# Initialisation of the routing tables for the short sample tile in the expert-routing stage

A Trainium2 kernel in raw Bass, reviewed for correctness before it was run.

## The reference

~~~python
import jax, jax.numpy as jnp
from jax import lax
import numpy as np
D_MODEL = 1024
BATCH = 1
SEQ = 512
DEPTH = 1
DEC_BATCH = 8
DEC_SEQ = 1
PAST_LEN = 1024
PAGE_SIZE = 128
HEAD_DIM = 64
HEADS_PER_GROUP = 4
ATTN_GROUPS = ((128, 1), (512, 4), (2048, 16))
N_GROUPS = 3
N_ATTN_HEADS = HEADS_PER_GROUP * N_GROUPS
ATTN_WIDTH = N_ATTN_HEADS * HEAD_DIM
ATTN_OUT_WIDTH = HEADS_PER_GROUP * HEAD_DIM
BAND_BLOCK = 128
CONV_WIDTH = D_MODEL // 2
CONV_K = 3
N_EXPERT_GROUPS = 4
EXPERTS_PER_GROUP = 8
N_EXPERTS = N_EXPERT_GROUPS * EXPERTS_PER_GROUP
TOP_K_IN_GROUP = 2
EXPERT_FF = D_MODEL // 4
IN_COLS = 3 * ATTN_WIDTH + 3 * CONV_WIDTH + 2 * D_MODEL
RMS_EPS = 1e-6
kernel_name = 'hybrid_dilated_shortconv_hmoe_step'
def _rmsnorm(x, g):
    x32 = x.astype(jnp.float32)
    y = x32 * lax.rsqrt(jnp.mean(x32 * x32, axis=-1, keepdims=True) + RMS_EPS)
    return (y * g.astype(jnp.float32)).astype(x.dtype)
def _alibi_slopes():
    i = jnp.arange(1, N_ATTN_HEADS + 1, dtype=jnp.float32)
    return (2.0 ** (-8.0 * i / N_ATTN_HEADS)).reshape(N_GROUPS, HEADS_PER_GROUP)
def _dilated_band_attention(q, k, v, slopes, window, dilation):
    b, s, h, dh = q.shape
    n_back = window // dilation
    sub_len = s // dilation
    nblk = -(-sub_len // BAND_BLOCK)
    pad_len = nblk * BAND_BLOCK - sub_len
    def blocks(a):
        a = a.astype(jnp.float32).reshape(b, sub_len, dilation, h, dh)
        a = jnp.pad(a, ((0, 0), (0, pad_len), (0, 0), (0, 0), (0, 0)))
        return a.reshape(b, nblk, BAND_BLOCK, dilation, h, dh)
    def band(a):
        a = jnp.pad(blocks(a), ((0, 0), (1, 0), (0, 0), (0, 0), (0, 0), (0, 0)))
        return jnp.concatenate([a[:, :-1], a[:, 1:]], axis=2)
    qb, kb, vb = blocks(q), band(k), band(v)
    qi = jnp.arange(BAND_BLOCK)
    ki = jnp.arange(2 * BAND_BLOCK) - BAND_BLOCK
    delta = qi[:, None] - ki[None, :]
    key_idx = jnp.arange(nblk)[:, None] * BAND_BLOCK + ki[None, :]
    mask = ((delta >= 0) & (delta <= n_back))[None] & (key_idx >= 0)[:, None, :]
    bias = -slopes[:, None, None] * (delta * dilation).astype(jnp.float32)[None]
    sc = jnp.einsum('bnqrhd,bnkrhd->bnrhqk', qb, kb) * (dh ** -0.5) + bias[None, None, None]
    sc = jnp.where(mask[None, :, None, None], sc, -jnp.inf)
    m = jnp.max(sc, axis=-1, keepdims=True)
    e = jnp.exp(sc - m)
    den = jnp.sum(e, axis=-1, keepdims=True)
    o = jnp.einsum('bnrhqk,bnkrhd->bnqrhd', e / den, vb)
    o = o.reshape(b, nblk * BAND_BLOCK, dilation, h, dh)[:, :sub_len].reshape(b, s, h, dh)
    lse = (m + jnp.log(den))[..., 0].transpose(0, 1, 4, 2, 3)
    lse = lse.reshape(b, nblk * BAND_BLOCK, dilation, h)[:, :sub_len].reshape(b, s, h)
    return o, lse
def _dilated_cached_attention(q, k_new, v_new, kv_buf, slopes, window, dilation):
    buf_len = kv_buf.shape[1]
    t = q.shape[1]
    dh = q.shape[-1]
    offs = dilation * jnp.arange(window // dilation + 1)
    rows = buf_len + jnp.arange(t)[:, None] - offs[None, :]
    valid = rows >= 0
    rows = jnp.maximum(rows, 0)
    k_ext = jnp.concatenate([kv_buf[:, :, 0], k_new], axis=1).astype(jnp.float32)
    v_ext = jnp.concatenate([kv_buf[:, :, 1], v_new], axis=1).astype(jnp.float32)
    kg = k_ext[:, rows]
    vg = v_ext[:, rows]
    sc = (jnp.einsum('bthd,btjhd->bhtj', q.astype(jnp.float32), kg) * (dh ** -0.5)
          - slopes[:, None, None] * offs.astype(jnp.float32)[None, None, :])
    sc = jnp.where(valid[None, None], sc, -jnp.inf)
    m = jnp.max(sc, axis=-1, keepdims=True)
    e = jnp.exp(sc - m)
    den = jnp.sum(e, axis=-1, keepdims=True)
    o = jnp.einsum('bhtj,btjhd->bthd', e / den, vg)
    lse = (m + jnp.log(den))[..., 0].transpose(0, 2, 1)
    return o, lse
def _mix_groups(outs, lses, dtype):
    alpha = jax.nn.softmax(jnp.stack(lses, axis=-1), axis=-1)
    o = jnp.einsum('bthg,bthgd->bthd', alpha, jnp.stack(outs, axis=3))
    return o.reshape(o.shape[0], o.shape[1], ATTN_OUT_WIDTH).astype(dtype)
def _causal_conv(u, prefix, conv_w):
    t = u.shape[1]
    ext = jnp.concatenate([prefix, u], axis=1)
    y = sum(conv_w[j] * ext[:, j:j + t] for j in range(CONV_K))
    return y, ext[:, t:]
def _hier_moe(h, w_rg, b_rg, w_re, b_re, w_gate_e, w_up_e, w_down_e):
    bsz, t, _ = h.shape
    lg = (h @ w_rg).astype(jnp.float32) + b_rg.astype(jnp.float32)
    pg = jax.nn.softmax(lg, axis=-1)
    gidx = jnp.argmax(lg, axis=-1)
    p_top = jnp.take_along_axis(pg, gidx[..., None], axis=-1)
    le = ((h @ w_re).astype(jnp.float32) + b_re.astype(jnp.float32)).reshape(bsz, t, N_EXPERT_GROUPS, EXPERTS_PER_GROUP)
    le_sel = jnp.take_along_axis(le, gidx[..., None, None], axis=2)[..., 0, :]
    top_v, top_i = lax.top_k(le_sel, TOP_K_IN_GROUP)
    w_top = jax.nn.softmax(top_v, axis=-1) * p_top
    inner = jnp.einsum('btk,btke->bte', w_top, jax.nn.one_hot(top_i, EXPERTS_PER_GROUP, dtype=jnp.float32))
    combine = jax.nn.one_hot(gidx, N_EXPERT_GROUPS, dtype=jnp.float32)[..., :, None] * inner[..., None, :]
    combine = combine.reshape(bsz, t, N_EXPERTS).astype(h.dtype)
    a = jnp.einsum('btd,edf->btef', h, w_gate_e)
    b = jnp.einsum('btd,edf->btef', h, w_up_e)
    return jnp.einsum('btef,efd->btd', jax.nn.silu(a) * b * combine[..., None], w_down_e)
def _front(x, c, g_mix, w_ada, b_ada, w_in):
    mod = (jax.nn.silu(c) @ w_ada + b_ada)[:, None, :]
    shift1, scale1, gate1, shift2, scale2, gate2 = jnp.split(mod, 6, axis=-1)
    h = _rmsnorm(x, g_mix) * (1 + scale1) + shift1
    aw, cw = ATTN_WIDTH, CONV_WIDTH
    pts = [aw, 2 * aw, 3 * aw, 3 * aw + cw, 3 * aw + 2 * cw, 3 * aw + 3 * cw, 3 * aw + 3 * cw + D_MODEL]
    q, k, v, b_gate, c_gate, u_in, gate_a, gate_b = jnp.split(h @ w_in, pts, axis=-1)
    bsz, t = x.shape[:2]
    q, k, v = (z.reshape(bsz, t, N_GROUPS, HEADS_PER_GROUP, HEAD_DIM) for z in (q, k, v))
    return (q, k, v), c_gate * u_in, b_gate, gate_a, gate_b, (gate1, shift2, scale2, gate2)
def _back(x, mods, o_attn, o_conv, gate_a, gate_b, w_pa, w_pb, w_o, g_ffn,
          w_rg, b_rg, w_re, b_re, w_gate_e, w_up_e, w_down_e):
    gate1, shift2, scale2, gate2 = mods
    merged = jax.nn.sigmoid(gate_a) * (o_attn @ w_pa) + jax.nn.sigmoid(gate_b) * (o_conv @ w_pb)
    x = x + gate1 * (merged @ w_o)
    h = _rmsnorm(x, g_ffn) * (1 + scale2) + shift2
    return x + gate2 * _hier_moe(h, w_rg, b_rg, w_re, b_re, w_gate_e, w_up_e, w_down_e)
def _prompt_layer(x, c, lw):
    g_mix, w_ada, b_ada, w_in, conv_w, *back = lw
    (q, k, v), u, b_gate, gate_a, gate_b, mods = _front(x, c, g_mix, w_ada, b_ada, w_in)
    slopes = _alibi_slopes()
    s = x.shape[1]
    outs, lses, kv_rows = [], [], []
    for g, (window, dilation) in enumerate(ATTN_GROUPS):
        o, lse = _dilated_band_attention(q[:, :, g], k[:, :, g], v[:, :, g], slopes[g], window, dilation)
        outs.append(o)
        lses.append(lse)
        kv_rows.append(jnp.stack([k[:, :, g], v[:, :, g]], axis=2)[:, s - min(window, s):])
    o_attn = _mix_groups(outs, lses, x.dtype)
    y_conv, conv_state = _causal_conv(u, jnp.zeros_like(u[:, :CONV_K - 1]), conv_w)
    y = _back(x, mods, o_attn, b_gate * y_conv, gate_a, gate_b, *back)
    return y, (*kv_rows, conv_state)
def _sample_layer(x, c, kv_bufs, conv_buf, lw):
    g_mix, w_ada, b_ada, w_in, conv_w, *back = lw
    (q, k, v), u, b_gate, gate_a, gate_b, mods = _front(x, c, g_mix, w_ada, b_ada, w_in)
    slopes = _alibi_slopes()
    outs, lses, kv_rows = [], [], []
    for g, ((window, dilation), kv_buf) in enumerate(zip(ATTN_GROUPS, kv_bufs)):
        o, lse = _dilated_cached_attention(q[:, :, g], k[:, :, g], v[:, :, g], kv_buf, slopes[g], window, dilation)
        outs.append(o)
        lses.append(lse)
        kv_rows.append(jnp.stack([k[:, :, g], v[:, :, g]], axis=2))
    o_attn = _mix_groups(outs, lses, x.dtype)
    y_conv, conv_state = _causal_conv(u, conv_buf, conv_w)
    y = _back(x, mods, o_attn, b_gate * y_conv, gate_a, gate_b, *back)
    return y, (*kv_rows, conv_state)
def setup_inputs(seed: int = 0) -> dict:
    key = jax.random.key(seed)
    ks = jax.random.split(key, 28)
    def nrm(k, shape, scale):
        return scale * jax.random.normal(k, shape, jnp.float32)
    def kv_shape(window):
        return (DEPTH, DEC_BATCH, min(window, PAST_LEN), 2, HEADS_PER_GROUP, HEAD_DIM)
    return {
        'x_prompt': nrm(ks[0], (BATCH, SEQ, D_MODEL), 1.0),
        'x_sample': nrm(ks[1], (DEC_BATCH, DEC_SEQ, D_MODEL), 1.0),
        'cache_kv_w128': nrm(ks[2], kv_shape(ATTN_GROUPS[0][0]), 1.0),
        'cache_kv_w512': nrm(ks[3], kv_shape(ATTN_GROUPS[1][0]), 1.0),
        'cache_kv_w2048': nrm(ks[4], kv_shape(ATTN_GROUPS[2][0]), 1.0),
        'cache_conv': nrm(ks[5], (DEPTH, DEC_BATCH, CONV_K - 1, CONV_WIDTH), 1.0),
        'c_prompt': nrm(ks[6], (BATCH, D_MODEL), 1.0),
        'c_sample': nrm(ks[7], (DEC_BATCH, D_MODEL), 1.0),
        'g_mix': 1.0 + nrm(ks[8], (DEPTH, D_MODEL), 0.02),
        'w_ada': nrm(ks[9], (DEPTH, D_MODEL, 6 * D_MODEL), 0.5 * D_MODEL ** -0.5),
        'b_ada': nrm(ks[10], (DEPTH, 6 * D_MODEL), 0.02),
        'w_in': nrm(ks[11], (DEPTH, D_MODEL, IN_COLS), D_MODEL ** -0.5),
        'conv_w': nrm(ks[12], (DEPTH, CONV_K, CONV_WIDTH), CONV_K ** -0.5),
        'w_pa': nrm(ks[13], (DEPTH, ATTN_OUT_WIDTH, D_MODEL), ATTN_OUT_WIDTH ** -0.5),
        'w_pb': nrm(ks[14], (DEPTH, CONV_WIDTH, D_MODEL), CONV_WIDTH ** -0.5),
        'w_o': nrm(ks[15], (DEPTH, D_MODEL, D_MODEL), D_MODEL ** -0.5),
        'g_ffn': 1.0 + nrm(ks[16], (DEPTH, D_MODEL), 0.02),
        'w_router_group': nrm(ks[17], (DEPTH, D_MODEL, N_EXPERT_GROUPS), D_MODEL ** -0.5),
        'b_router_group': nrm(ks[18], (DEPTH, N_EXPERT_GROUPS), 0.01),
        'w_router_expert': nrm(ks[19], (DEPTH, D_MODEL, N_EXPERTS), D_MODEL ** -0.5),
        'b_router_expert': nrm(ks[20], (DEPTH, N_EXPERTS), 0.01),
        'w_gate_e': nrm(ks[21], (DEPTH, N_EXPERTS, D_MODEL, EXPERT_FF), D_MODEL ** -0.5),
        'w_up_e': nrm(ks[22], (DEPTH, N_EXPERTS, D_MODEL, EXPERT_FF), D_MODEL ** -0.5),
        'w_down_e': nrm(ks[23], (DEPTH, N_EXPERTS, EXPERT_FF, D_MODEL), EXPERT_FF ** -0.5),
        'g_final': 1.0 + nrm(ks[24], (D_MODEL,), 0.02),
    }
def reference(x_prompt, x_sample, cache_kv_w128, cache_kv_w512, cache_kv_w2048, cache_conv,
              c_prompt, c_sample, g_mix, w_ada, b_ada, w_in, conv_w, w_pa, w_pb, w_o, g_ffn,
              w_router_group, b_router_group, w_router_expert, b_router_expert,
              w_gate_e, w_up_e, w_down_e, g_final):
    xp, xs = x_prompt, x_sample
    st_p, st_s = [], []
    for l in range(DEPTH):
        lw = (g_mix[l], w_ada[l], b_ada[l], w_in[l], conv_w[l], w_pa[l], w_pb[l], w_o[l], g_ffn[l],
              w_router_group[l], b_router_group[l], w_router_expert[l], b_router_expert[l],
              w_gate_e[l], w_up_e[l], w_down_e[l])
        xp, sp = _prompt_layer(xp, c_prompt, lw)
        xs, ss = _sample_layer(xs, c_sample, (cache_kv_w128[l], cache_kv_w512[l], cache_kv_w2048[l]),
                               cache_conv[l], lw)
        st_p.append(sp)
        st_s.append(ss)
    y_prompt = _rmsnorm(xp, g_final)
    y_sample = _rmsnorm(xs, g_final)
    p_kv128, p_kv512, p_kv2048, p_conv = (jnp.stack(z) for z in zip(*st_p))
    s_kv128, s_kv512, s_kv2048, s_conv = (jnp.stack(z) for z in zip(*st_s))
    return (y_prompt, y_sample, p_kv128, p_kv512, p_kv2048, p_conv, s_kv128, s_kv512, s_kv2048, s_conv)
_drawn_inputs = setup_inputs
def setup_inputs(seed=0):
    import zlib
    import numpy as np
    out = dict(_drawn_inputs(seed))
    spreads = {}
    factors = {'cache_kv_w128': 4.087,
     'cache_kv_w512': 2.921,
     'g_ffn': 4.638,
     'b_router_group': 8.0,
     'b_router_expert': 8.0,
     'g_final': 2.814}
    for name, (base, spread) in spreads.items():
        noise = np.random.default_rng([zlib.crc32(name.encode()), seed]).standard_normal(out[name].shape)
        drawn = base * np.exp(spread * noise) if base else spread * noise
        out[name] = __import__('jax').numpy.asarray(drawn.astype(out[name].dtype))
    for name, factor in factors.items():
        out[name] = (out[name] * factor).astype(out[name].dtype)
    return out
~~~

## The kernel before

This version read memory that it had not written, or went out of bounds:

~~~text
RuntimeError: Attempt to read data for sbuf tensor arena_b (id: 9) accessed memory that's partially uninitialized
~~~

Parts that the change does not touch are left out, as marked.

~~~python
from contextlib import ExitStack
import numpy as np
import concourse.bass as bass
from concourse import mybir
F32 = mybir.dt.float32
F32R = mybir.dt.float32r
I32 = mybir.dt.int32
U32 = mybir.dt.uint32
ALU = mybir.AluOpType
ACT = mybir.ActivationFunctionType
AX = mybir.AxisListType
P = 128
D = 1024
KD = D // P
TP = 512
TS = 8
T = TP + TS
NB = TP // P
HALF = T // 2
G, H, DH = 3, 4, 64
AW = G * H * DH
OW = H * DH
CW = D // 2
CF = CW // P
DIL = (1, 4, 16)
WIN = (128, 512, 2048)
PAST = 1024
SLOPE = (2.0 ** (-8.0 * np.arange(1, G * H + 1) / (G * H))).reshape(G, H)
NG, EG = 4, 8
NE = NG * EG
FF = D // 4
FE = FF // P
EPS = 1e-6
SCALE = DH ** -0.5
BIG = 1e30
SKIP = 4096.0
R = 64
RBITS = R.bit_length() - 1
OVER = 2 * T // (R + 1)
NTILE = NE + OVER
KEYS = tuple(min(w // d, (PAST if w > PAST else w) // d) for w, d in zip(WIN, DIL))
# ... lines 42 to 44 left out
AT = AW // P
ORDER = ([("v", V0 + f, f) for f in range(AT)] + [("k", K0 + f, f) for f in range(AT)]
# ... lines 47 to 50 left out
NQKV = 3 * AT
NCONV = NQKV + 3 * CF
NEARLY = NCONV + 4
TURNED = (2, 4, 5, 7)
WRING = 2
UNITS = [(b, h) for b in range(NB) for h in range(H)]
ERING = 5
EUN = 4
AHEAD = EUN
# ... lines 60 to 65 left out
def hybrid_step(nc, x_prompt, x_sample, kv0, kv1, kv2, cache_conv, c_prompt, c_sample, g_mix, w_ada, b_ada, w_in,
# ... lines 67 to 69 left out
    with ctx:
        ctx.enter_context(nc.allow_non_contiguous_dma(reason="small vectors"))
        def sem(name):
            return ctx.enter_context(nc.semaphore(name))
# ... lines 74 to 79 left out
        with nc.sbuf_tensor("w_parts", [P, 2, 2, KD, P], F32R) as w_parts, \
                nc.sbuf_tensor("h_parts", [P, 2, KD, T], F32R) as h_parts:
            pass
        near = layout["X"]
        arena = ctx.enter_context(nc.sbuf_tensor("arena", [P, near], F32))
        arena_b = ctx.enter_context(nc.sbuf_tensor("arena_b", [P, at - near], F32))
# ... lines 86 to 141 left out
        EW = 6 * D
# ... lines 143 to 198 left out
        NV = 40
# ... lines 200 to 202 left out
        iota_g = etake(NE)
        v_top = cube(etake(5 * 8), 5)
        g_top = cube(etake(5 * 8), 5)
        g_ix = etake(8).bitcast(U32)
        e_ix = etake(8).bitcast(U32)
# ... lines 208 to 210 left out
        inside = etake(NE)
        ohe = etake(5 * 2 * NE).rearrange("p (t k e) -> p t k e", t=5, k=2)
        member = cube(etake(5 * NE), 5)
        past = cube(etake(6 * NE), 6)
        rows_of = etake(5 * 2 * 2).rearrange("p (t k v) -> p t k v", t=5, k=2)
        oh_rows = etake(5 * 2 * 2 * NE).rearrange("p (t k v e) -> p t k v e", t=5, k=2, v=2)
        at_rank = cube(etake(2 * NE), 2)
        rk = cube(etake(5 * 2), 5)
        first_row = etake(1)
        ex = etake(5 * 5)
# ... lines 221 to 253 left out
        ps = [ctx.enter_context(nc.psum_tensor(f"bank{i}", [P, 512], F32)) for i in range(8)]
        q_d = nc.dram_tensor("q_scratch", [TS, AW], F32).ap()
        mod_d = nc.dram_tensor("mod_scratch", [1 + TS, 6 * D], F32).ap()
        h_d = nc.dram_tensor("h_scratch", [2 * T, D // 2], F32).ap()
        y_d = nc.dram_tensor("y_scratch", [4 * T, D // 2], F32).ap()
# ... lines 259 to 399 left out
        NU = len(UNITS)
        S_AT = 12
# ... lines 402 to 433 left out
        NPV = n_pv
        unit_end = {bt[1]: pv_after[i] for i, bt in enumerate(batches) if bt[0] == "p" and bt[5]}
        def width(b):
            return sum(n for _, n in segments(b))
        RB = [(4 if i == 0 else i - 1) for i in range(5)]
        rows = [P, P, P, P, TS]
        TAIL = (4, 0, 1, 2, 3)
        kv = (kv0, kv1, kv2)
        p_kv = (p_kv128, p_kv512, p_kv2048)
        s_kvo = (s_kv128, s_kv512, s_kv2048)
        ada_v = w_ada[0].rearrange("(s k p) (g n) -> g s k p n", k=2, p=P, g=3)
        xp_v = x_prompt[0].rearrange("(t p) d -> t p d", p=P)
        yp_v = y_prompt[0].rearrange("(t p) d -> t p d", p=P)
        xs_v = x_sample.rearrange("b o d -> (b o) d")
        ys_v = y_sample.rearrange("b o d -> (b o) d")
        def at_least(eng, s, v):
            if not (isinstance(v, int) and v <= 0):
                eng.wait_ge(s, v)
        block = ctx.enter_context(nc.Block())
        @block.sync
        def _(sp):
            def load_ada(a):
                if a >= 4:
                    sp.wait_ge(s_adamm, a)
                dst = ada0[a] if a < 4 else ada
                for k in range(2):
                    sp.dma_start(dst[:, k], ada_v[a // 4, a % 4, k]).then_inc(s_ada[min(a, 3)], 16)
            def load_tile(n):
                sp.dma_start(ring[:, n % WRING].rearrange("p k n -> p (k n)"), w_in[n]).then_inc(s_win[n % WRING], 16)
            for a in range(4):
                if a == 3:
                    load_tile(0)
                load_ada(a)
                if a == 1:
                    for i in range(5):
                        sp.dma_start(x[0:rows[i], i], xp_v[i] if i < 4 else xs_v).then_inc(s_x[i], 16)
            for n in range(1, len(ORDER)):
                if n == NQKV + 2:
                    sp.wait_ge(s_adamm, 12)
                    for g in range(G):
                        sp.dma_start(cache[0:KEYS[g], g], kv[g][0, 0]).then_inc(s_key, 16)
                if n >= WRING:
                    sp.wait_ge(s_wlo, n - WRING + 1)
                load_tile(n)
                if n % 2 == 1 and 4 <= (n + 5) // 2 < 12:
                    load_ada((n + 5) // 2)
                if n == NCONV + 1:
                    sp.wait_ge(s_smpv, 1)
                    sp.dma_start(wpa.rearrange("p c n -> p (c n)"), w_pa).then_inc(s_wp, 16)
                    sp.dma_start(wpb.rearrange("p c n -> p (c n)"), w_pb).then_inc(s_wp, 16)
                if n == NCONV + 6:
                    sp.wait_ge(s_pv, NPV)
                    sp.wait_ge(s_ustw, 32)
                    sp.dma_start(wo[0].rearrange("p k n -> p (k n)"), w_o[0]).then_inc(s_wo, 16)
            sp.wait_ge(s_half, 2 * len(ORDER))
            sp.dma_start(wrt.rearrange("p k n -> p (k n)"), w_router).then_inc(s_wr, 16)
            sp.dma_start(rbias, b_router.to_broadcast([P, NG + NE])).then_inc(s_rb, 16)
            sp.dma_start(wo[1].rearrange("p k n -> p (k n)"), w_o[1]).then_inc(s_wo, 16)
            sp.wait_ge(s_proj, KD)
            for i in RB:
                sp.dma_start(x[0:rows[i], i], xp_v[i] if i < 4 else xs_v).then_inc(s_xr[i], 16)
            sp.wait_ge(s_mrg, KD)
            sp.wait_ge(s_gfu, 1)
            def load_gate_up(e, j):
                s1 = w_gate_up[e] if isinstance(e, int) else w_gate_up[bass.ds(e, 1)].rearrange("o j p n -> (o j) p n")
                for jj in range(2):
                    sp.dma_start(gu_at[j][:, 2 * D * jj:2 * D * (jj + 1)], s1[jj]).then_inc(s_eg[j], 16)
            def load_down(e, j):
                s1 = w_down[e] if isinstance(e, int) else w_down[bass.ds(e, 1)].rearrange("o p n -> (o p) n")
                sp.dma_start(dn_at[j], s1).then_inc(s_ed[j], 16)
            for j in range(EUN):
                if j == EUN - 1:
                    sp.wait_ge(s_wom, 10)
                load_gate_up(j, j)
                load_down(j, j)
            with sp.Fori(1, NE // EUN) as it:
                for j in range(EUN):
                    sp.wait_ge(s_gu, EUN * it + (j + 1 - EUN))
                    load_gate_up(EUN * it + j, j)
                    sp.wait_ge(s_y, EUN * it + (j + 1 - EUN))
                    load_down(EUN * it + j, j)
            sp.wait_ge(s_over, 1)
            n_over = sp.value_load(nover[0:1, 0:1], min_val=0, max_val=OVER)
            with sp.If(n_over > 0):
                with sp.Fori(0, n_over) as o:
                    sp.wait_ge(s_y, o + NE)
                    e = sp.value_load(owner[0:1, bass.ds(o, 1)], min_val=0, max_val=NE - 1)
                    load_gate_up(e, 0)
                    load_down(e, 0)
            sp.wait_ge(s_moe, 1)
            y4 = y_d.rearrange("(t k j) d -> t k (j d)", k=2, j=2)
            sp.dma_start(y_s, y4[TP:T]).then_inc(s_yk[4], 16)
            for i in range(4):
                sp.dma_start(yk[:, i], y4[i * P:(i + 1) * P]).then_inc(s_yk[i], 16)
                if i == 0:
                    sp.dma_start(gfin_b, g_final.rearrange("(o d) -> o d", o=1).to_broadcast([P, D])).then_inc(s_gf, 16)
            for n, i in enumerate(TAIL):
                sp.wait_ge(s_res, n + 1)
                sp.dma_start(yp_v[i] if i < 4 else ys_v, res[0:rows[i], i]).then_inc(s_out, 16)
            sp.wait_ge(s_out, 16 * 5)
        @block.gpsimd
        def _(pool):
            own = [0]
            def inverse_root(n, i):
                pool.wait_ge(s_ms, n + 1)
                t = rstd[0:rows[i], i:i + 1]
                pool.tensor_tensor(t, t, minus_half[0:rows[i]], ALU.pow).then_inc(s_rstd, 1)
            def link(ins):
                own[0] += 1
                ins.then_inc(s_pool, 1)
                pool.wait_ge(s_pool, own[0])
            pool.memset(minus_half, -0.5)
            link(pool.memset(ident, 1.0))
            link(pool.affine_select(out=ident, in_=ident, compare_op=ALU.is_equal, fill=0.0, base=0,
                                    pattern=[[-1, P]], channel_multiplier=1))
            pool.engine_nop().then_inc(s_ident, 1)
            pool.iota(delta_i, pattern=[[-1, 512]], base=384, channel_multiplier=1).then_inc(s_bias, 1)
            pool.iota(delta_f, pattern=[[-1, 512]], base=384, channel_multiplier=1,
                      allow_small_or_imprecise_dtypes=True).then_inc(s_bias, 1)
            link(pool.iota(nb0, pattern=[[1, 256]], base=-P, channel_multiplier=-1,
                           allow_small_or_imprecise_dtypes=True))
            link(pool.affine_select(out=nb0, in_=nb0, compare_op=ALU.is_ge, fill=-BIG, base=P,
                                    pattern=[[-1, 256]], channel_multiplier=1))
            link(pool.affine_select(out=nb0, in_=nb0, compare_op=ALU.is_ge, fill=-BIG, base=0,
                                    pattern=[[1, 256]], channel_multiplier=-1))
            for i in range(5):
                inverse_root(i, i)
            pool.wait_ge(s_bias, 4)
            for nb in (nb1, nb2):
                link(pool.affine_select(out=nb, in_=nb, compare_op=ALU.is_ge, fill=-BIG, base=384,
                                        pattern=[[-1, 512]], channel_multiplier=1))
            for h in range(H):
                for g, nb, lo, n in ((0, nb0, 0, 256), (1, nb1, 256, 512), (2, nb2, 768, 512)):
                    ins = pool.tensor_scalar(bias[:, h, lo:lo + n], nb, float(SLOPE[g, h] / SCALE), None, ALU.mult)
            link(ins)
            for f in range(CF):
                link(pool.memset(uT[:, f, 0:2], 0.0))
            pool.engine_nop().then_inc(s_bias, 1)
            pool.wait_ge(s_tok, 2 * AT)
            n_kv = 0
            for g in range(G):
                nt = p_kv[g].shape[2] // P
                for a, (tok, stok) in enumerate(((ktok, ks), (vtok, vtok[0:TS, 4]))):
                    dst = p_kv[g][0, 0].rearrange("(t p) a h d -> p t a (h d)", p=P)[:, :, a]
                    pool.dma_start(dst, tok[:, 4 - nt:4, g * OW:(g + 1) * OW]).then_inc(s_kv, 16)
                    pool.dma_start(s_kvo[g][0, :, 0].rearrange("b a h d -> b a (h d)")[:, a],
                                   stok[:, g * OW:(g + 1) * OW]).then_inc(s_kv, 16)
                    n_kv += 2
            pool.dma_start(s_conv[0, :, 0], cache_conv[0, :, 1]).then_inc(s_kv, 16)
            pool.wait_ge(s_kv, 16 * (n_kv + 1))
            pool.engine_nop().then_inc(s_bias, 1)
            pool.wait_ge(s_adaev, 3)
            for j in range(4):
                dst = mod_d.rearrange("r (g j n) -> j r g n", g=3, j=4)[j][:, 1:3]
                pool.dma_start(dst, mods[32 * j:32 * j + 1 + TS, 4:12].rearrange("p (g s) n -> p g (s n)", g=2)
                               ).then_inc(s_modw, 16)
            pool.wait_ge(s_tok, NQKV)
            pool.dma_start(q_d, qs).then_inc(s_qw, 16)
            pool.wait_ge(s_qw, 16)
            pool.wait_ge(s_modw, 64)
            for g in range(G):
                if g:
                    pool.wait_ge(s_kqp, g)
                pool.dma_start(qb.rearrange("p (b f) -> p b f", b=TS),
                               q_d[:, g * OW:(g + 1) * OW].rearrange("(o b) f -> o b f", o=1)
                               .to_broadcast([P, TS, OW])).then_inc(s_qr, 16)
            for h in range(H):
                for g in range(G):
                    pool.iota(biasS[:, h, g], pattern=[[DIL[g], P]], base=-DIL[g] * KEYS[g], channel_multiplier=0,
                              allow_small_or_imprecise_dtypes=True)
            link(pool.engine_nop())
            for h in range(H):
                for g in range(G):
                    ins = pool.tensor_scalar(biasS[:, h, g], biasS[:, h, g], float(SLOPE[g, h] / SCALE), None, ALU.mult)
            link(ins)
            pool.engine_nop().then_inc(s_bias, 1)
            pool.wait_ge(s_kq, G)
            for g in range(G):
                pool.dma_start(cache[0:KEYS[g], g], kv[g][0, 1]).then_inc(s_val, 16)
            pool.wait_ge(s_sread, G * (NU + 1))
            md = mod_d[:, 2 * D:6 * D].rearrange("r (v d) -> r v d", v=4)
            pool.dma_start(mod_p, md[0:1].to_broadcast([P, 4, D])).then_inc(s_modr, 16)
            pool.dma_start(mod_s, md[1:1 + TS]).then_inc(s_modr, 16)
            pool.wait_ge(s_odd if (len(batches) - 1) % 2 else s_even, (len(batches) - 1) // 2 + 1)
            pool.dma_start(gffn_b, g_ffn.to_broadcast([P, D])).then_inc(s_modr, 16)
            pool.dma_start(p_conv[0, 0], ustate[0:2]).then_inc(s_ustw, 16)
            pool.dma_start(s_conv[0, :, 1], ustate[2:2 + TS]).then_inc(s_ustw, 16)
            pool.wait_ge(s_ustw, 32)
            pool.wait_ge(s_smo, 1)
            f = dict(allow_small_or_imprecise_dtypes=True)
            pool.iota(iota_e, pattern=[[1, NTILE]], base=0, channel_multiplier=0, **f)
            pool.iota(iota_g.rearrange("p (i g) -> p i g", g=NG), pattern=[[0, EG], [1, NG]], base=0,
                      channel_multiplier=0, **f)
            pool.iota(slot_i.rearrange("p (j s) -> p j s", j=2), pattern=[[0, 2], [1, R]], base=0,
                      channel_multiplier=0, **f)
            pool.iota(rows_of[:, :, :, 0], pattern=[[2 * P, 5], [0, 2]], base=-int(SKIP), channel_multiplier=2, **f)
            pool.iota(rows_of[:, :, :, 1], pattern=[[4 * P, 5], [2, 2]], base=-int(SKIP), channel_multiplier=4, **f)
            pool.memset(first_row, SKIP)
            pool.memset(upper, 1.0)
            pool.memset(ones, 1.0)
            pool.memset(past[:, 0], 0.0)
            pool.memset(member[:, 4], 0.0)
            link(pool.memset(lgt.rearrange("p t e -> p (t e)"), -BIG))
            link(pool.affine_select(out=first_row, in_=first_row, compare_op=ALU.is_ge, fill=SKIP + 1.0, base=R - 1,
                                    pattern=[[0, 1]], channel_multiplier=-1))
            link(pool.affine_select(out=upper, in_=upper, compare_op=ALU.is_gt, fill=0.0, base=0,
                                    pattern=[[1, P]], channel_multiplier=-1))
            pool.engine_nop().then_inc(s_const, 1)
            for n, i in enumerate(RB):
                inverse_root(5 + n, i)
                pool.wait_ge(s_h2, 2 * n + 2)
                dst = h_d.rearrange("(t j) d -> t (j d)", j=2)[i * P:i * P + rows[i]]
                pool.dma_start(dst, h2t[0:rows[i], n % 2]).then_inc(s_h2w[n % 2], 16)
            pool.wait_ge(s_wom, 10)
            link(pool.memset(hg.rearrange("p a b -> p (a b)"), 0.0))
            pool.wait_ge(s_lists, 1)
            pool.wait_ge(s_h2w[0], 48)
            pool.wait_ge(s_h2w[1], 32)
            last_read, last_written = pool.to_reg(2 * T - 1), pool.to_reg(4 * T - 1)
            def apart(s, v):
                if not (isinstance(v, int) and v <= 0):
                    pool.wait_ge(s, v)
                    pool.sem_inc(s_go, 1)
            def gather(e, j, ix):
                apart(s_t, e - EUN + 1)
                pool.tensor_copy(gi[:, j:j + 1], lists[:, 0, ix]).then_inc(s_gx, 1)
                apart(s_gx, e + 1)
                pool.indirect_dma_start(out=hg[:, j], out_offset=None, in_=h_d,
                                        in_offset=bass.IndirectOffsetOnAxis(ap=gi[:, j:j + 1], axis=0),
                                        bounds_check=last_read, oob_is_err=False).then_inc(s_hg[j], 16)
            def scatter(e, j, ix, landed):
                apart(s_sc[j], landed)
                pool.tensor_copy(si[:, j:j + 1], lists[:, 1, ix]).then_inc(s_sx, 1)
                apart(s_sx, e + 1)
                apart(s_ye, e + 1)
                pool.indirect_dma_start(out=y_d, out_offset=bass.IndirectOffsetOnAxis(ap=si[:, j:j + 1], axis=0),
                                        in_=ys[:, j], in_offset=None, bounds_check=last_written, oob_is_err=False
                                        ).then_inc(s_sc[j], 16)
            def column(e):
                return slice(e, e + 1) if isinstance(e, int) else bass.ds(e, 1)
            def four(it, last=False):
                e0 = EUN * it
                for j in range(EUN):
                    ahead = j + AHEAD
                    if not last or ahead < EUN:
                        gather(e0 + ahead, ahead % EUN, column(e0 + ahead))
                    scatter(e0 + j, j, column(e0 + j), 16 * it)
            for e in range(AHEAD):
                gather(e, e, column(e))
            four(0)
            with pool.Fori(1, NE // EUN - 1) as it:
                four(it)
            four(NE // EUN - 1, True)
            for j in range(EUN):
                pool.wait_ge(s_sc[j], 16 * (NE // EUN))
            pool.wait_ge(s_over, 1)
            n_over = pool.value_load(nover[0:1, 0:1], min_val=0, max_val=OVER)
            with pool.If(n_over > 0):
                with pool.Fori(0, n_over) as o:
                    apart(s_ye, o + NE)
                    gather(o + NE, 0, bass.ds(o + NE, 1))
                    scatter(o + NE, 0, bass.ds(o + NE, 1), 16 * o + 16 * (NE // EUN))
                    apart(s_sc[0], 16 * o + (16 * (NE // EUN) + 16))
            pool.engine_nop().then_inc(s_moe, 1)
            for n, i in enumerate(TAIL):
                inverse_root(10 + n, i)
        def copy_h2(act, n):
            r = rows[RB[n]]
            for c in range(2):
                act.wait_ge(s_h2T, 2 * n + c + 1)
                if n and c == 0:
                    act.wait_ge(s_rt, n)
                act.activation(h2T[:, 4 * c:4 * c + 4, 0:r],
                               ps[6 + c][:].rearrange("p (k t) -> p k t", k=4)[:, :, 0:r], ACT.Copy).then_inc(s_h2c, 1)
        @block.scalar
        def _(act):
            act.dma_start(crow[0:1], c_prompt).then_inc(s_c, 16)
            act.dma_start(crow[1:1 + TS], c_sample).then_inc(s_c, 16)
            act.dma_start(ccrow[0:2 * TS], cache_conv[0].rearrange("b j c -> (b j) c")).then_inc(s_c, 16)
            act.dma_start(ccrow[2 * TS:2 * TS + 3], conv_w[0]).then_inc(s_c, 16)
            act.dma_start(g8, g_mix.rearrange("o (k p) -> (o k) p", p=P)).then_inc(s_c, 16)
            for j in range(4):
                src = b_ada[0].rearrange("(g j s n) -> j g (s n)", g=3, j=4, s=4)[j:j + 1]
                act.dma_start(ada_bias[32 * j:32 * j + 32].rearrange("p (g s) n -> p g (s n)", g=3),
                             src.to_broadcast([32, 3, 512])).then_inc(s_c, 16)
            act.wait_ge(s_c, 16 * 9)
            act.activation(crow, crow, ACT.Silu).then_inc(s_csilu, 1)
            for i in range(5):
                act.wait_ge(s_x[i], 16)
                at_least(act, s_sq, i)
                act.activation(region("VTOK", 0, D, rows[i]),
                               x[0:rows[i], i], ACT.Square, accum_out=ssq[0:rows[i], i:i + 1]).then_inc(s_sq, 1)
            def split(n):
                if n < len(ORDER):
                    act.wait_ge(s_win[n % WRING], 16 * (n // WRING + 1))
                    at_least(act, s_half, 2 * (n - 1))
                    act.activation(w_parts[:, n % 2, 0], ring[:, n % WRING], ACT.Copy).then_inc(s_whi, 1)
            def feature(n, s):
                kind, _, f = ORDER[n]
                if s == 0:
                    split(n + 1)
                if kind in "ub":
                    return
                act.wait_ge(s_half, 2 * n + s + 1)
                src = ps[s][:, 0:HALF]
                span = slice(s * HALF, (s + 1) * HALF)
                if kind in "vkq":
                    if kind == "v" and s == 0:
                        at_least(act, s_tokT, n - 1)
                    dst = {"v": vst[:, n % 2], "k": kT[:, f], "q": qT[:, f]}[kind]
                    act.activation(dst[:, span], src, ACT.Copy).then_inc(s_feat, 1)
                elif kind == "c":
                    if f:
                        act.wait_ge(s_u, 2 * f)
                    act.activation(cgate[:, span], src, ACT.Copy).then_inc(s_cg, 1)
                elif kind in ("ga", "gb"):
                    if n == NCONV and s == 0:
                        act.wait_ge(s_qk, G * (NU + 1))
                    if f >= 2 and s == 0:
                        act.wait_ge(s_mrg, f - 1)
                    dst = sig[:, (0 if kind == "ga" else 2) + f % 2]
                    act.activation(dst[:, span], src, ACT.Sigmoid).then_inc(s_sig, 1)
            split(0)
            act.wait_ge(s_mod, 1)
            for k in range(KD):
                act.wait_ge(s_xT, k + 2)
                j, cc = k // 4, k % 4
                at_least(act, s_hD, k - 1)
                for dst in (h_tmp[:, k % 3], h_parts[:, 0, k, 0:TP])[0:2 - k % 2]:
                    ins = act.activation(dst, ps[TURNED[k % 4]][:], ACT.Identity,
                                         bias=modT[:, cc, 32 * j:32 * j + 1],
                                         scale=modT[:, cc, 64 + 32 * j:65 + 32 * j])
                ins.then_inc(s_hA, 1)
            for n in range(NQKV):
                for s in range(2):
                    feature(n, s)
            act.wait_ge(s_bias, 6)
            for what, *a in plan:
                if what == "half":
                    feature(*a)
                elif what.startswith("turn"):
                    i = a[0]
                    bank = ps[5 + i % 2]
                    act.wait_ge(s_pT, i + 1)
                    if what == "turn":
                        n = len(batches[i][3]) * P
                        at_least(act, s_pv, pv_after[i - 2] if i >= 2 else 0)
                        ins = act.activation(probT[:, i % 2, 0:n], bank[:, 0:n], ACT.Copy)
                    elif what == "turn_o":
                        ins = act.activation(attnT[:, :, a[1] * P:(a[1] + 1) * P],
                                             bank[:, 0:2 * P].rearrange("p (c t) -> p c t", c=2), ACT.Copy)
                    elif what == "turn_s":
                        flat = smT.rearrange("p a b -> p (a b)")
                        act.activation(flat[:, 0:64], bank[:, 0:64], ACT.Copy)
                        ins = act.activation(flat[0:64, 64:96], bank[0:64, 64:96], ACT.Copy)
                    else:
                        ins = act.activation(ustate, bank[0:2 + TS, :], ACT.Copy)
                    ins.then_inc(s_odd if i % 2 else s_even, 1)
                if what == "exp":
                    u = a[0]
                    b = UNITS[u][0]
                    act.wait_ge(s_neg, no(u) + 1)
                    act.activation(prob[:, u % 2, 0:width(b)], prob[:, u % 2, 0:width(b)], ACT.Exp,
                                   bias=negm[:, u % 2:u % 2 + 1], accum_out=den[:, u % 2:u % 2 + 1]
                                   ).then_inc(s_exp, 1)
                elif what == "qs":
                    act.wait_ge(s_neg, S_AT + 1)
                    act.activation(scS[:, :, 0:323], scS[:, :, 0:323], ACT.Exp).then_inc(s_exp, 1)
            for n in range(NEARLY, len(ORDER)):
                for s in range(2):
                    feature(n, s)
            for n, i in enumerate(RB):
                r = rows[i]
                if n:
                    copy_h2(act, n - 1)
                for c, total in enumerate((ssq, mx)):
                    half = slice(512 * c, 512 * (c + 1))
                    act.wait_ge(s_x2, 2 * n + c + 1)
                    act.activation(h2t[0:r, n % 2, half], x[0:r, i, half], ACT.Square, scale=1.0 / 32.0,
                                   accum_out=total[0:r, i:i + 1]).then_inc(s_sq2, 1)
            copy_h2(act, 4)
            act.wait_ge(s_ex, 1)
            act.activation(ex, ex, ACT.Exp).then_inc(s_exp2, 1)
            def expert(e, j, last=None):
                b = j % 2
                act.wait_ge(s_t, e + 1)
                at_least(act, s_gu, e - 1)
                act.activation(hTe[:, b], ps[b][:], ACT.Copy).then_inc(s_te, 1)
            def silu_of(e, j):
                b = j % 2
                act.wait_ge(s_gu, e + 1)
                at_least(act, s_am, e - 1)
                act.activation(silu[:, b], ps[2 + b][:, 0:P], ACT.Silu).then_inc(s_si, 1)
            def four(it, last=False):
                e0 = EUN * it
                for j in range(EUN):
                    if not last or j + 1 < EUN:
                        expert(e0 + (j + 1), j + 1)
                    silu_of(e0 + j, j)
            expert(0, 0)
            four(0)
            with act.Fori(1, NE // EUN - 1) as it:
                four(it)
# ... lines 837 to 848 left out
        def _(dve):
# ... lines 850 to 1055 left out
            def choose(n):
# ... lines 1057 to 1063 left out
                link(dve.tensor_tensor(lg[:, 0:NG + NE], ps[0][0:r, 64 * n:64 * n + 36], rbias[0:r], ALU.add))
                link(dve.max(g_top[0:r, i], lg[:, NE:NV]))
                link(dve.max_index(g_ix[0:r], g_top[0:r, i], lg[:, NE:NV]))
                link(dve.tensor_copy(g_f[0:r], g_ix[0:r, 0:1]))
                link(dve.tensor_scalar(outside[0:r], iota_g[0:r], g_f[0:r], -BIG, ALU.not_equal, ALU.mult))
                link(dve.tensor_tensor(inside[0:r], lg[:, 0:NE], outside[0:r], ALU.add))
                link(dve.max(v_top[0:r, i], inside[0:r]))
                link(dve.max_index(e_ix[0:r], v_top[0:r, i], inside[0:r]))
                link(dve.tensor_copy(e_f[0:r, i], e_ix[0:r, 0:2]))
                link(dve.tensor_tensor(ohe[0:r, i], iota_e[0:r, 0:NE].unsqueeze(1).to_broadcast([r, 2, NE]),
                                       wide(e_f[0:r, i], NE), ALU.is_equal))
                dve.tensor_tensor(member[0:r, i], ohe[0:r, i, 0], ohe[0:r, i, 1], ALU.add).then_inc(s_mem, 1)
                dve.wait_ge(s_mem, n + 1)
                link(dve.tensor_tensor(past[:, n + 1], past[:, n], member[:, i], ALU.add))
                link(dve.tensor_tensor(oh_rows[0:r, i], ohe[0:r, i].unsqueeze(2).to_broadcast([r, 2, 2, NE]),
                                       wide(rows_of[0:r, i], NE), ALU.mult))
            def place(n):
                i = RB[n]
                r = rows[i]
                dve.wait_ge(s_rank, n + 1)
                link(dve.tensor_tensor(at_rank[0:r], ohe[0:r, i],
                                       ps[1][0:r, NE * n:NE * n + NE].unsqueeze(1).to_broadcast([r, 2, NE]), ALU.mult))
                link(dve.tensor_reduce(rk[0:r, i], at_rank[0:r], AX.X, ALU.add))
                dve.tensor_tensor(oh_slot[0:r, i], slot_i[0:r].unsqueeze(1).to_broadcast([r, 2, P]),
                                  wide(rk[0:r, i], P), ALU.is_equal).then_inc(s_ohs, 1)
            for n, i in enumerate(RB):
                r = rows[i]
# ... lines 1091 to 1122 left out
            dve.tensor_tensor(ex[:, 0:20].rearrange("p (t g) -> p t g", t=5), lgt[:, :, NE:NE + NG],
                              g_top[:, :, 0:1].to_broadcast([P, 5, NG]), ALU.subtract)
            link(dve.tensor_tensor(ex[:, 20:25].unsqueeze(2), v_top[:, :, 1:2], v_top[:, :, 0:1], ALU.subtract))
            dve.engine_nop().then_inc(s_ex, 1)
            place(4)
# ... lines 1128 to 1137 left out
            link(dve.tensor_tensor(wk[:, :, 1], ex[:, 20:25], wk[:, :, 0], ALU.mult))
            dve.tensor_tensor(oh_w, ohe, wide(wk, NE), ALU.mult).then_inc(s_ohw, 1)
            dve.wait_ge(s_wsl, 1)
            link(dve.tensor_copy(per_slot[:, 2, 0:NE], ps[5][:, 0:NE]))
# ... lines 1142 to 1149 left out
            def extra_places():
                link(dve.tensor_tensor(at_tile, ohe, before.unsqueeze(1).unsqueeze(1).to_broadcast([P, 5, 2, NE]),
                                       ALU.mult))
                link(dve.tensor_reduce(bk, at_tile, AX.X, ALU.add))
                link(dve.tensor_copy(rank_i, rk))
                link(dve.tensor_scalar(rank_i, rank_i, R - 1, None, ALU.bitwise_and))
                link(dve.tensor_copy(slotk, rank_i))
                link(dve.tensor_tensor(turns, rk, slotk, ALU.subtract))
                link(dve.tensor_scalar(turns, turns, 1.0 / R, None, ALU.mult))
            def extra_rows():
# ... lines 1160 to 1594 left out
_OUTS = [(1, TP, D), (TS, 1, D), (1, 1, 128, 2, H, DH), (1, 1, 512, 2, H, DH), (1, 1, 512, 2, H, DH),
# ... lines 1596 to 1620 left out
def kernel(**inputs):
# ... lines 1622 to 1625 left out
    for name, a in laid_out({name: np.asarray(a) for name, a in inputs.items()}).items():
        a = np.ascontiguousarray(a)
        arrays[f"in_{name}"] = a
        args.append(nc.dram_tensor(f"in_{name}", a.shape, mybir.dt.from_np(a.dtype), kind="ExternalInput").ap())
    for i, shape in enumerate(_OUTS):
        args.append(nc.dram_tensor(f"out_{i}", shape, F32, kind="ExternalOutput").ap())
# ... lines 1632 to 1635 left out
~~~

## The change

The routing stage keeps five token tiles side by side, and tile 4 holds only the eight sample rows. Several later VectorE steps work on all 128 partitions of all five tiles at once. The change has GpSimd give the tile-4 slices of the one-hot choices, the ranks and the two top-value tables a defined value of zero, next to the existing memsets of `member`, `past` and `lgt`. The valid eight rows are then overwritten by `choose` and `place`, so the batched steps read only written memory.

~~~diff
--- before.py
+++ after.py
@@ -632,8 +632,12 @@
             pool.memset(upper, 1.0)
             pool.memset(ones, 1.0)
             pool.memset(past[:, 0], 0.0)
             pool.memset(member[:, 4], 0.0)
+            pool.memset(ohe[:, 4], 0.0)
+            pool.memset(rk[:, 4], 0.0)
+            pool.memset(v_top[:, 4], 0.0)
+            pool.memset(g_top[:, 4], 0.0)
             link(pool.memset(lgt.rearrange("p t e -> p (t e)"), -BIG))
             link(pool.affine_select(out=first_row, in_=first_row, compare_op=ALU.is_ge, fill=SKIP + 1.0, base=R - 1,
                                     pattern=[[0, 1]], channel_multiplier=-1))
             link(pool.affine_select(out=upper, in_=upper, compare_op=ALU.is_gt, fill=0.0, base=0,
~~~

## The check

The check is the build for the chip, then a run in the instruction-level simulator with its race detector on. The run must end, and the outputs must be finite and agree with the reference within bounds. The ways it can end:

A. it passes
B. a data race: two accesses to the same memory (SBUF, PSUM or DRAM) that nothing orders, a PSUM bank conflict among them
C. a semaphore race: a wait that different increments can meet, or an increment or clear that is not ordered with a wait and can change what the wait sees
D. deadlock or hang: instructions wait on each other for ever, whether the build finds the cycle, the simulator stops, or the run times out
E. NaN or inf turns up in an output or on the way
F. wrong values: finite, but they differ from the reference by more than the check allows
G. a read of memory that was never written or still holds another tile's data, or an access out of bounds
H. the build refuses the kernel: no space, an operand or instruction that the hardware rules do not allow, or a check of the builder such as low-precision accumulation
I. the chip stops the program with an error

## The review, before the run

**What the change must cover.** `rows = [P, P, P, P, TS]`, so `choose(0)` and `place(0)` run with `i = 4`, `r = 8`. They write only `[0:8]` of `g_top`, `v_top`, `ohe` and `rk`. These later steps read all partitions:
- `ex[:, 0:20]` is built from `lgt` and `g_top[:, :, 0:1]`.
- `ex[:, 20:25]` is built from `v_top`.
- `oh_w` is built from `ohe` and `wk`.
- `at_tile` is built from `ohe`; `rank_i` and `turns` are built from `rk`.

All four missing tables now have tile 4 set. `lgt`, `member[:, 4]` and `past[:, 0]` were set already. The old first fault, the read of `g_top[:, 4]` in partitions 8 to 127, is closed.

**Ordering of the new memsets.** They stand before `link(pool.memset(lgt...))` and before the `s_const` increment. `choose` writes `lgt` rows that the same block fills, so VectorE already needs `s_const` first; that wait is in an omitted part. The new writes add no semaphore increments, so every `s_pool` count in `link` is unchanged.

**Reused arena space.** `v_top` and `g_top` follow `iota_g`; `ohe` lies directly before `member`; `rk` lies directly before `first_row`. Those neighbours are written by GpSimd at the same point, after `s_sread`, `s_ustw` and `s_smo`. An older buffer still live under only the new slices is possible but unlikely.

**Legality.** The memsets are fp32, in SBUF, from partition 0. `ohe[:, 4]` is a plain `[P, 2, 32]` pattern. Nothing here should be refused.

**Other short-tile tables.** `oh_slot`, `oh_rows` and `e_f` are still written only in `[0:r]`. Of these, the visible VectorE code reads only `e_f`, with `[0:r]`. The TensorE reads are omitted; a full-height read of tile 4 there would be another uninitialised read.

**Values in the padding rows: the least trusted place.** Take partition 8 of tile 4.
- `lgt` holds `-BIG`, which is -1e30, in all 40 columns, including the four group columns `NE:NE+NG`.
- `g_top[:, 4]` is now 0.0. The group differences are therefore -1e30 - 0 = -1e30, four times.
- `act.activation(ex, ex, ACT.Exp)` turns them into four zeros.
- `v_top` gives 0 - 0 = 0, whose exponential is 1.

The weight that the reference asks for is 1 / (sum of group exponentials × (1 + ex)). In a valid row the sum is at least 1, because the maximum contributes exp(0). In the padding row the sum is 0, so the denominator is 0 × 2 = 0 and its reciprocal is inf.

The lines that compute `wk[:, :, 0]` are omitted, but the next one is visible and uses all partitions: `dve.tensor_tensor(wk[:, :, 1], ex[:, 20:25], wk[:, :, 0], ALU.mult)` gives 1 × inf = inf. Then `dve.tensor_tensor(oh_w, ohe, wide(wk, NE), ALU.mult)` gives 0 × inf = NaN, because `ohe[:, 4]` is zero there.

Zero is thus a defined value for `g_top` but not a consistent one. Matching the `-BIG` of `lgt` would give differences of 0, exponentials of 1 and a sum of 4.

Whether this shows depends on two things. Matmuls that contract only `[0:r]` would keep the NaN out of the outputs. A simulator that rejects a non-finite operand stops at `wk` or `oh_w` regardless. A full-height contraction would spread NaN into the slot weights.

**Valid rows.** Real rows are overwritten before use, so finite results should not change. Rank values of 0 in padding give `turns = 0`, and zero one-hots contribute nothing.

Chances: A 0.30, B 0.05, C 0.01, D 0.02, E 0.43, F 0.04, G 0.13, H 0.01, I 0.01.

Forecast: E

## The result

The version produced NaN or inf.

~~~text
NonfiniteError: arena_b has 120 nonfinite elements, 18.75%
~~~

## The repair

A later version passed the same check. Against the failing version:

~~~diff
--- before.py
+++ after.py
@@ -630,19 +630,19 @@
             pool.iota(rows_of[:, :, :, 1], pattern=[[4 * P, 5], [2, 2]], base=-int(SKIP), channel_multiplier=4, **f)
             pool.memset(first_row, SKIP)
             pool.memset(upper, 1.0)
             pool.memset(ones, 1.0)
             pool.memset(past[:, 0], 0.0)
             pool.memset(member[:, 4], 0.0)
             pool.memset(ohe[:, 4], 0.0)
             pool.memset(rk[:, 4], 0.0)
             pool.memset(v_top[:, 4], 0.0)
-            pool.memset(g_top[:, 4], 0.0)
+            pool.memset(g_top[:, 4], -BIG)
             link(pool.memset(lgt.rearrange("p t e -> p (t e)"), -BIG))
             link(pool.affine_select(out=first_row, in_=first_row, compare_op=ALU.is_ge, fill=SKIP + 1.0, base=R - 1,
                                     pattern=[[0, 1]], channel_multiplier=-1))
             link(pool.affine_select(out=upper, in_=upper, compare_op=ALU.is_gt, fill=0.0, base=0,
                                     pattern=[[1, P]], channel_multiplier=-1))
             pool.engine_nop().then_inc(s_const, 1)
             for n, i in enumerate(RB):
                 inverse_root(5 + n, i)
                 pool.wait_ge(s_h2, 2 * n + 2)
~~~

## Why

The fault is the value chosen in `pool.memset(g_top[:, 4], 0.0)`. It makes partitions 8 to 127 of tile 4 readable, but it disagrees with the neighbouring `link(pool.memset(lgt.rearrange("p t e -> p (t e)"), -BIG))`.

Tile 4 has `TS` = 8 rows, so `choose` writes `g_top[0:r, i]` in partitions 0 to 7 only. In the other 120 partitions the memset values survive until the batched steps read all `P` partitions.

The arithmetic for one padding row runs as follows.
- `ex[:, 0:20]` is `lgt[:, :, NE:NE + NG]` minus `g_top[:, :, 0:1]`. In tile 4 that is -1e30 - 0 = -1e30 for each of the four groups.
- `act.activation(ex, ex, ACT.Exp)` turns the four differences into 0.
- `ex[:, 20:25]` is `v_top` minus `v_top`, which is 0 - 0 = 0, and its exponential is 1.
- The reference weight divides by the sum of the group exponentials. A real row has a sum of at least 1, because its maximum contributes exp(0). The padding row has a sum of 0, and dividing by it gives inf.

The lines that form the sum and `wk[:, :, 0]` are left out, so the division is inferred from the reference and from the use of `wk` after it.

The tool's count fits this closely. The 120 elements match partitions 8 to 127 in one column. They are 18.75% of 640, and 640 is 128 partitions times 5 tiles, which fits an operand of shape `[P, 5]` that is bad in one tile only. The full `oh_w` would also be 18.75% bad, but with 120 × 64 = 7680 elements, and the full `wk` would have 240. The stop therefore came at a `[P, 5]` operand, before `oh_w` was formed. The message names only `arena_b`. It does not say whether this operand was the reciprocal, `wk[:, :, 0]` or `wk[:, :, 1]`, nor whether the check fired on a write or a read.

The repair changes one line, to `pool.memset(g_top[:, 4], -BIG)`. The differences become -1e30 - (-1e30) = 0 exactly, the exponentials 1 and the sum 4. With 1 + 1 = 2 for the pair of experts, the weight comes, by the same inference about the left-out lines, to 1/8, which is finite. `ohe[:, 4]` is zero in those rows, so `oh_w` gets 0 × 1/8 = 0 and the padding contributes nothing.

This is a cure and not a mere silencing of the check: the padding row now has a well-defined softmax, and the zero one-hot removes its weight. Since the printed difference holds only that line and the later version passed, the value of `g_top` is settled as the cause.

The memsets of `ohe`, `rk` and `v_top` stay as they were and did not cause the stop. The zero in `v_top` is harmless because both of its operands come from the same table. Which of the four tables the earlier uninitialised read had hit is not shown.

## On a chip

If the left-out lines divide as inferred above, the chip should form the same inf in the padding rows, though no chip run is shown, and `dve.tensor_tensor(oh_w, ohe, wide(wk, NE), ALU.mult)` would turn it into 0 × inf = NaN in tile 4, since it spans all partitions. Whether that NaN reaches an output depends on how many partitions the left-out matmuls contract over, so real harm is possible but not shown.

## The review in hindsight

The forecast was right and the cause was named. The deciding step was to put the memset values through the arithmetic: "-1e30 - 0 = -1e30, four times", then a sum of 0 and a reciprocal of inf. It also named the consistent value, "Matching the `-BIG` of `lgt`", which is the line of the repair.

Two points were loose. The stop was placed "at `wk` or `oh_w`"; the reported 120 elements at 18.75% mean a `[P, 5]` operand, which rules out `oh_w` as the first stop. "The old first fault, the read of `g_top[:, 4]`" was stated as fact, although the earlier message named only `arena_b`. Neither affected the forecast.

## What to carry to other kernels

When padding rows are filled to cure an uninitialised read, carry the fill values through every later step that spans all partitions, above all a subtract, an exponential, a sum and a division. A fill that stands for a row's maximum has to agree with the fill of the row itself, or the softmax sum can be 0. Multiplying by a zero mask afterwards does not help, because 0 × inf is NaN. The count and percentage in a nonfinite message give the number of bad elements and, up to rounding, the operand's size, which helps to narrow down the step.
